# A change to a kernel

A Trainium2 kernel in raw Bass. Each change is traced through the code before it is run; then its result is given, and at the end why.

## The inputs

From the reference program:

~~~python
D_MODEL = 1024
BATCH = 1
SEQ = 256
DEPTH = 1
HEAD_DIM = 64
Q_BLOCK = 128
N_BRANCH = 4
BRANCH_WIDTH = 256
MOBA_HEADS = 4
MOBA_BLOCK = 256
MOBA_TOPK = 3
DIFF_HEADS = 4
DIFF_QK_DIM = 32
DIFF_V_DIM = 2 * DIFF_QK_DIM
SB_HEADS = 4
SWA_Q_HEADS = 4
SWA_KV_HEADS = 2
SWA_WINDOW = 128
REL_BUCKETS = 32
REL_MAX_DIST = 128
N_BIAS_HEADS = MOBA_HEADS + DIFF_HEADS + SWA_Q_HEADS
N_GROUPS = 4
EXPERTS_PER_GROUP = 8
N_EXPERTS = N_GROUPS * EXPERTS_PER_GROUP
EXPERT_TOPK = 2
D_EXPERT = 512
MOE_BLOCK = 128
NORM_EPS = 1e-6
MOBA_COLS = 3 * MOBA_HEADS * HEAD_DIM
DIFF_COLS = DIFF_HEADS * (4 * DIFF_QK_DIM + DIFF_V_DIM)
SB_COLS = 3 * SB_HEADS * HEAD_DIM
SWA_COLS = (SWA_Q_HEADS + 2 * SWA_KV_HEADS) * HEAD_DIM
IN_COLS = MOBA_COLS + DIFF_COLS + SB_COLS + SWA_COLS
kernel_name = "hybrid_gated_moba_diff_stickbreak_swa_hmoe"
_drawn_inputs = setup_inputs
def setup_inputs(seed: int = 0) -> dict:
    key = jax.random.key(seed)
    ks = jax.random.split(key, 24)
    def nrm(k, shape, scale):
        return jax.random.normal(k, shape, jnp.float32) * scale
    return {
        "x": nrm(ks[0], (BATCH, SEQ, D_MODEL), 1.0),
        "rel_bias": nrm(ks[1], (REL_BUCKETS, N_BIAS_HEADS), 0.5),
        "g_mix": 1.0 + nrm(ks[2], (DEPTH, D_MODEL), 0.02),
        "w_in": nrm(ks[3], (DEPTH, D_MODEL, IN_COLS), D_MODEL ** -0.5),
        "diff_lq1": nrm(ks[4], (DEPTH, DIFF_QK_DIM), 0.1),
        "diff_lk1": nrm(ks[5], (DEPTH, DIFF_QK_DIM), 0.1),
        "diff_lq2": nrm(ks[6], (DEPTH, DIFF_QK_DIM), 0.1),
        "diff_lk2": nrm(ks[7], (DEPTH, DIFF_QK_DIM), 0.1),
        "diff_subln": 1.0 + nrm(ks[8], (DEPTH, DIFF_V_DIM), 0.02),
        "swa_sinks": nrm(ks[9], (DEPTH, SWA_Q_HEADS), 1.0),
        "w_gate": nrm(ks[10], (DEPTH, N_BRANCH, D_MODEL, D_MODEL), D_MODEL ** -0.5),
        "w_br": nrm(ks[11], (DEPTH, N_BRANCH, BRANCH_WIDTH, D_MODEL), BRANCH_WIDTH ** -0.5),
        "w_o": nrm(ks[12], (DEPTH, D_MODEL, D_MODEL), D_MODEL ** -0.5),
        "g_ffn": 1.0 + nrm(ks[13], (DEPTH, D_MODEL), 0.02),
        "w_route_group": nrm(ks[14], (DEPTH, D_MODEL, N_GROUPS), D_MODEL ** -0.5),
        "b_route_group": nrm(ks[15], (DEPTH, N_GROUPS), 0.01),
        "w_route_expert": nrm(ks[16], (DEPTH, D_MODEL, N_EXPERTS), D_MODEL ** -0.5),
        "b_route_expert": nrm(ks[17], (DEPTH, N_EXPERTS), 0.01),
        "w1": nrm(ks[18], (DEPTH, N_EXPERTS, D_MODEL, D_EXPERT), D_MODEL ** -0.5),
        "w3": nrm(ks[19], (DEPTH, N_EXPERTS, D_MODEL, D_EXPERT), D_MODEL ** -0.5),
        "w2": nrm(ks[20], (DEPTH, N_EXPERTS, D_EXPERT, D_MODEL), D_EXPERT ** -0.5),
        "g_final": 1.0 + nrm(ks[21], (D_MODEL,), 0.02),
    }
def setup_inputs(seed=0):
    import zlib
    import numpy as np
    out = dict(_drawn_inputs(seed))
    spreads = {}
    factors = {'diff_subln': 9.782,
     'swa_sinks': 45.652,
     'b_route_group': 64.0,
     'b_route_expert': 4.767,
     'g_final': 7.523,
     'g_ffn': 3.242}
    for name, (base, spread) in spreads.items():
        noise = np.random.default_rng([zlib.crc32(name.encode()), seed]).standard_normal(out[name].shape)
        drawn = base * np.exp(spread * noise) if base else spread * noise
        out[name] = jnp.asarray(drawn.astype(out[name].dtype))
    for name, factor in factors.items():
        out[name] = (out[name] * factor).astype(out[name].dtype)
    return out
~~~

## The kernel

This version passes the check below. Parts that the changes do not touch are left out, as marked.

~~~python
from contextlib import ExitStack
import concourse.bass as bass
from concourse import mybir
F32 = mybir.dt.float32
F32R = mybir.dt.float32r
BF16 = mybir.dt.bfloat16
I32 = mybir.dt.int32
ALU = mybir.AluOpType
ACT = mybir.ActivationFunctionType
AX = mybir.AxisListType.X
P = 128
TOK = 256
NT = TOK // P
D = 1024
KD = D // P
HD = 64
EPS = 1e-6
BANK = 512
NEG = 1.0e30
C_ID, C_SLOT, C_IOTA = 0, 128, 192
C_GE, C_ONE, C_DIAG, C_W = 232, 360, 488, 872
CAP = 64
NG, EPG = 4, 8
NE = NG * EPG
DE = 512
CE = DE // P
PAIRS = NE // 2
BLOCKS = TOK // CAP
UNIT = 4096
# ... lines 30 to 36 stand in the diff
LOOPS = 2
LAST_PIECES = ((0, 0, 0, 0, 4), (0, 0, 0, 4, 8),
               (0, 2, 0, 0, 2), (0, 2, 0, 2, 4), (0, 2, 0, 4, 6), (0, 2, 0, 6, 7), (0, 2, 0, 7, 8),
               (0, 4, 0, 0, 2), (0, 4, 0, 2, 4), (0, 4, 1, 0, 2), (0, 4, 1, 2, 3), (0, 4, 1, 3, 4))
PIECED = 1
LAST_COLS = (slice(0, BANK), slice(BANK, BANK + TOK), slice(BANK + TOK, D))
MAP = 3 * P
TILE_COLS = [(0, P), (P, MAP)]
# ... lines 45 to 53 left out
def projection_blocks():
    s64, s32 = HD ** -0.5, 32 ** -0.5
# ... lines 56 to 66 left out
def hybrid_decoder_layer(nc, a, out):
# ... lines 68 to 70 left out
    for b in range(1, 4):
        stream += [("gate", b, 0), ("br", b - 1, 0), ("gate", b, 1)]
    stream += [("br", 3, 0), ("wo", 0, 0), ("wo", 1, 0)]
    slot_uses = [sum(u % RING1 == s for u in range(len(stream))) for s in range(RING)]
    slot_uses = [n if k < RING1 else 0 for k, n in enumerate(slot_uses)]
    where = {x: u for u, x in enumerate(stream)}
    split = [x for x in stream if x[0] != "br"]
    with ExitStack() as ctx:
        at = [16512]
        def place(name, shape, dt=F32, offset=None):
            size = 2 if dt == BF16 else 4
            for n in shape[1:]:
                size *= n
            if offset is None:
                offset = at[0]
                at[0] += (size + 31) // 32 * 32
# ... lines 87 to 96 left out
        sub = place("sub", [P, HD])
# ... lines 98 to 113 left out
        hidT = place("hidT", [P, CE, P], offset=hT_at + 4 * D + 4 * DE)
# ... lines 115 to 125 left out
        warm = scalars[:, 2:3]
# ... lines 127 to 134 left out
        ring_at = 229344 - RING * UNIT * 4
        units = [place(f"unit{s}", [P, UNIT], offset=ring_at + 4 * UNIT * ((s + 3) % RING)) for s in range(RING)]
# ... lines 137 to 142 left out
        xg = place("xg", [P, NT, D], offset=ring_at + 4 * UNIT * 9)
# ... lines 144 to 152 left out
        head_squares = place("head_squares", [P, 2, TOK], offset=oT_at)
# ... lines 154 to 173 left out
        remainder = [place(f"remainder{i}", [P, KD, HD]) for i in range(2)]
# ... lines 175 to 186 left out
        flag = place("flag", [P, 1], I32)
# ... lines 188 to 197 left out
        assert at[0] <= sig_at + 8 * KD * HD
# ... lines 199 to 211 left out
        gate = place("gate", [P, NT, NE], offset=hT_at + 4 * D)
        assert after_split <= ring_at
        unused = place("unused", [P, NT, BANK], offset=ring_at + 4 * UNIT * 7)
        dram_vec = nc.dram_tensor("dram_vec", (12, MAP), F32, kind="Internal").ap()
        ident = cst[:, C_ID:C_ID + P]
        at_or_after = cst[:, C_GE:C_GE + P]
        ones = cst[:, C_ONE:C_ONE + P]
        slot_no = cst[:, C_SLOT:C_SLOT + CAP]
# ... lines 220 to 226 stand in the diff
        s_last = [sem(f"s_last{i}") for i in range(len(LAST_PIECES))]
        first_pieces = (s["first_half"], s["piece1"], s["piece2"])
        def split_count(xi, k):
            return 4 + 2 * (xi - 1) + k // 4 + 1 if xi else k // 2 + 1
        def parts(xi, piece):
            u = where[split[xi]]
            size = 4 if xi else 2
            ks = slice(size * piece, size * piece + size)
            cols = slice(BANK - TOK, BANK) if split[xi] == ("in", 5, 0) else slice(0, BANK)
# ... lines 236 to 244 left out
        def high_part(act, xi, piece):
            if xi == 0 and piece < 3:
                act.wait_ge(first_pieces[piece], 16)
            elif xi == 1 and piece == 0:
# ... lines 249 to 251 left out
            if split[xi] == ("in", 4, 0):
                act.wait_ge(s["queries"], 16 * 3)
            elif split[xi] == ("in", 5, 0):
                act.wait_ge(s["queries_two"], 16 * 2)
            part_free(act, xi)
            w, hi, lo = parts(xi, piece)
            nc.scalar.activation(hi, w, ACT.Copy).then_inc(s["high"], 1)
        def low_part(eng, ops, xi, piece):
            eng.wait_ge(s["high"], split_count(xi, (4 if xi else 2) * piece))
            w, hi, lo = parts(xi, piece)
            ops.tensor_tensor(lo, w, hi.bitcast(F32), ALU.subtract).then_inc(s["low"], 1)
        def branch_parts(b):
            u = where[("br", b, 0)]
# ... lines 265 to 269 left out
        main, over = moe_sems("moe"), moe_sems("over")
        s_over_unit = [sem(f"s_over_matrix{i}") for i in range(PAIR_UNITS // 2)]
        s_over_slot = sem("s_over_slot")
        def arrived(eng, unit):
            eng.wait_ge(s_unit[unit % RING1], 16 * (unit // RING1 + 1))
        def turn_of(n):
            return n if n < ONCE else n - 1
        def slot_of(n):
            return RING if n == ONCE else EXPERT_SLOTS[turn_of(n) % RING]
        def occupant_ahead(n):
            return n - RING - 1 if n - RING - 1 < ONCE else n - RING
        def unit_value(n, i=0):
            if n == ONCE:
                return 16
            k = slot_of(n)
            first = EXPERT_SLOTS.index(k)
            return i * (16 * PAIR_UNITS * STEP // RING) + 16 * (slot_uses[k] + (turn_of(n) - first) // RING + 1)
        def free_of(n, i=0):
            p, r = divmod(n, PAIR_UNITS)
            p = i * STEP + p
            return ((main["A"], p + 1), (main["B"], p + 1), (main["Y"], 2 * p + 2))[r // 2]
        def expert_source(r, expert):
            w = (a["w1"], a["w3"], a["w2"])[r // 2]
            e = expert + r % 2
            rows = CE if r >= 4 else KD
            return w[0, bass.ds(e, 1)].rearrange("e (p k) n -> p (e k) n", p=P, k=rows)
        def unit_view(k, r):
            return units[k][:].rearrange("p (k n) -> p k n", k=(CE if r >= 4 else KD))
# ... lines 298 to 302 left out
        def quarter(i):
            t, n = QUARTERS[i]
            return t, slice(n * BANK, (n + 1) * BANK), slice(n * HD, (n + 1) * HD)
# ... lines 306 to 313 left out
        def _(sp):
# ... lines 315 to 325 left out
            def small_loads():
# ... lines 327 to 333 left out
                sp.dma_start(cst[:, C_GE:], a["constants"][:, C_GE:]).then_inc(s["tri"], 16)
            def released(u):
# ... lines 336 to 338 left out
                elif kind == "gate":
                    sp.wait_ge(s["gate"], 4 * i + 2 * n + 2)
                elif kind == "br":
                    sp.wait_ge(s["br"], 4 * i + 4)
                else:
                    sp.wait_ge(s["wo"], 2 + 2 * i)
            def load_expert_unit(n, i=0, loop=False):
                if n <= RING and not loop:
                    k = slot_of(n)
                    if n == ONCE:
                        sp.wait_ge(s["absorbed"], 1)
                        sp.wait_ge(s["squared2"], 2 * NT)
                        sp.wait_ge(s["remains"], 2 * NT)
                    elif k < RING1:
                        released(max(u for u in range(len(stream)) if u % RING1 == k))
                    elif k < RING1 + 2:
                        sp.wait_ge(s["wo"], 2 + 2 * (k - RING1))
                    elif k == RING1 + 2:
                        sp.wait_ge(s["br"], 16)
                    elif k == RING1 + 3:
                        sp.wait_ge(s["sread"], 8)
                    else:
                        sp.wait_ge(s["pv"], 16)
                else:
                    sp.wait_ge(*free_of(occupant_ahead(n), i))
                p, r = divmod(n, PAIR_UNITS)
                sp.dma_start(unit_view(slot_of(n), r), expert_source(r, (i * STEP + p) * 2)).then_inc(s_unit[slot_of(n)], 16)
            w_in = a["w_in"][0].rearrange("(p k) n -> p k n", k=KD)
            w_o = a["w_o"][0].rearrange("(p k) n -> p k n", k=KD)
            for u, (kind, i, n) in enumerate(stream):
# ... lines 369 to 371 left out
                if kind == "in":
                    dst = dst[:].rearrange("p (k n) -> p k n", k=KD)
                    src = w_in[:, :, BANK * i:min(BANK * (i + 1), 2816)]
                    if i >= 4:
                        heads, done = (((0, 2), s["queries"]), ((1, 3), s["queries_two"]))[i - 4]
                        at_col = (MAP, TOK)[i - 4]
                        for nth, head in enumerate(heads):
                            to = dst[:, :, at_col + nth * HD:at_col + (nth + 1) * HD]
                            from_col = BANK * 4 + TOK + head * HD
                            sp.dma_start(to, w_in[:, :, from_col:from_col + HD]).then_inc(done, 16)
                        if i == 4:
                            sp.dma_start(dst[:, :, TOK:MAP], w_in[:, :, 2816 - P:2816]).then_inc(done, 16)
                            src, dst = src[:, :, 0:TOK], dst[:, :, 0:TOK]
                        else:
                            src, dst = src[:, :, 0:P], dst[:, :, MAP:BANK]
                elif kind == "gate":
                    src = a["w_gate"][0, i].rearrange("(p k) n -> p k n", k=KD)[:, :, BANK * n:BANK * (n + 1)]
                    dst = dst[:].rearrange("p (k n) -> p k n", k=KD)
                elif kind == "br":
                    src = a["w_br"][0, i].rearrange("(c p) n -> p c n", p=P)
                    dst = dst[:, 0:2 * D].rearrange("p (c n) -> p c n", c=2)
                else:
                    src = w_o[:, :, BANK * i:BANK * (i + 1)]
                    dst = dst[:].rearrange("p (k n) -> p k n", k=KD)
                if u == 0:
                    for piece, done in enumerate(first_pieces):
                        ks = slice(2 * piece, 2 * piece + 2)
                        sp.dma_start(dst[:, ks, :], src[:, ks, :]).then_inc(done, 16)
                    dst, src = dst[:, 6:, :], src[:, 6:, :]
                if u == 1:
                    sp.dma_start(dst[:, 0:4, :], src[:, 0:4, :]).then_inc(s["second_half"], 16)
                    dst, src = dst[:, 4:, :], src[:, 4:, :]
                sp.dma_start(dst, src).then_inc(s_unit[u % RING1], 16)
# ... lines 405 to 408 left out
                if u == 14:
                    load_expert_unit(0)
            for n in range(1, HALVED[0]):
                if n != ONCE:
                    load_expert_unit(n)
            for half in range(2):
                for n in HALVED:
                    if half == 0:
                        sp.wait_ge(s["wo_rows"], 1)
                    else:
                        sp.wait_ge(s["wo"], 2 * NT)
                    p, r = divmod(n, PAIR_UNITS)
                    size = (CE if r >= 4 else KD) // 2
                    rows = (slice(None), slice(size * half, size * half + size), slice(None))
# ... lines 423 to 441 stand in the diff
                    load_expert_unit(n, i, loop=True)
            count = PAIRS * PAIR_UNITS
            for n in range(head + LOOPS * span, count - PIECED * PAIR_UNITS):
                load_expert_unit(n)
            sp.wait_ge(s["pos"], 1)
            sp.dma_start(gfin[:], a["g_final"].partition_broadcast(P)).then_inc(s["late"], 16)
            for i, (before_last, r, n_half, k0, k1) in enumerate(LAST_PIECES):
                cols = slice(None) if n_half == 2 else slice(n_half * BANK, (n_half + 1) * BANK)
                n0 = count - (before_last + 1) * PAIR_UNITS + r
                for n in (n0, n0 + 1):
                    sp.wait_ge(*free_of(occupant_ahead(n)))
                    dst, src = unit_view(slot_of(n), r), expert_source(r, PAIRS * 2 - 2 - 2 * before_last + n % 2)
                    sp.dma_start(dst[:, k0:k1, cols], src[:, k0:k1, cols]).then_inc(s_last[i], 16)
            sp.wait_ge(s["flag"], 1)
            crowded = sp.value_load(flag[0:1, 0:1])
            with sp.If(crowded > CAP):
                sp.wait_ge(main["Y"], 2 * PAIRS)
                with sp.Fori(0, BLOCKS - 1) as b:
                    with sp.Fori(0, PAIRS) as p:
                        sp.wait_ge(over["comb"], b * PAIRS + p + 1)
                        for r in range(PAIR_UNITS):
                            sp.dma_start(unit_view(r, r), expert_source(r, p * 2)).then_inc(s_over_unit[r // 2], 16)
                sp.wait_ge(over["comb"], (BLOCKS - 1) * PAIRS + 1)
            for t, n, ready, count in ((0, 1, s["scaled"], 1), (1, 0, s["half1"], 1), (1, 1, s["scaled"], 2), (0, 0, s["half0"], 1)):
                sp.wait_ge(ready, count)
                cols = slice(n * BANK, (n + 1) * BANK)
                sp.dma_start(out[0, t * P:(t + 1) * P, cols], xg[:, t, cols]).then_inc(s["stored"], 16)
            sp.wait_ge(s["stored"], 16 * 2 * NT)
        @block.gpsimd
        def _(pool):
            pool.wait_ge(s["dvec"], 1)
            pool.dma_start(dram_vec, dvec[:]).then_inc(s["scratch"], 16)
# ... lines 474 to 479 stand in the diff
            nc.gpsimd.tensor_tensor(remainder[1][:], x[:, t, cols].rearrange("p (q k) -> p k q", k=KD), hk_1[:, t, :, qs],
                                    ALU.subtract).then_inc(s["remains"], 1)
            pool.wait_ge(s["xg"], 1)
            pool.wait_ge(s["rs"], NT + 1)
            nc.gpsimd.tensor_scalar(xg[:, 0, 0:BANK], xg[:, 0, 0:BANK], rs[:, 0:1], None, ALU.mult).then_inc(s["half0"], 1)
        @block.scalar
        def _(act):
            chain = [0]
            def link(ins):
                chain[0] += 1
                ins.then_inc(s["chain_a"], 1)
                act.wait_ge(s["chain_a"], chain[0])
            def root(n, src, scale, dst, done):
                act.wait_ge(s["sums"], n)
                nc.scalar.activation(dst, src, ACT.Sqrt, bias=eps, scale=scale).then_inc(done, 1)
            act.wait_ge(s["warm"], 3)
            link(nc.scalar.activation(warm, warm, ACT.Sqrt))
            root(1, ss[:, 0:1], 1.0 / D, rs[:, 0:1], s["rms"])
# ... lines 498 to 500 left out
            nc.scalar.activation(rs[:, 1:2], ss4[:, 1, 0:1], ACT.Sqrt, bias=ss4[:, 1, 1:2], scale=1.0 / D).then_inc(s["rms"], 1)
# ... lines 502 to 519 left out
            for u in range(6):
                for i in range(ends[u - 1] if u else 0, ends[u]):
                    if i % 2 == 0:
                        act.wait_ge(s["proj"], i + 1)
                        dst, src, scale = block_out(i)
                        nc.scalar.activation(dst, src, ACT.Copy, scale=scale).then_inc(s["projA"], 1)
# ... lines 526 to 530 left out
            def exponentials(st):
                b, h = divmod(st, 4)
# ... lines 533 to 559 left out
            def turned_high(b, c=1):
                act.wait_ge(s["oTps"], halves_turned(b, c))
                if b >= 1:
                    act.wait_ge(s["br"], 4 * b)
                if b == D_:
                    nc.scalar.activation(oT_hi[:, c, :], turned_part(b, c), ACT.Copy).then_inc(s["oTh"], 1)
                else:
                    nc.scalar.activation(oT_hi[:].rearrange("p c t -> p (c t)"), bank[7][:], ACT.Copy).then_inc(s["oTh"], 1)
            exponentials(0)
            for st in range(16):
                b, h = divmod(st, 4)
# ... lines 571 to 585 left out
                if st % 4 == 1:
                    u, w, hi, lo = branch_parts(st // 4)
                    arrived(act, u)
                    nc.scalar.activation(hi, w, ACT.Copy).then_inc(s["brh"], 1)
                if st == 15:
                    turned_high(D_, 0)
                n, t = divmod(h, 2)
                act.wait_ge(s["gate"], st + 1)
                if b >= 1:
                    act.wait_ge(s["mrg"], 4 * (b - 1) + h + 1)
# ... lines 596 to 602 stand in the diff
            turned_high(D_, 1)
            for half in range(2):
                high_part(act, 15, half)
            for j in range(4):
                t, i = divmod(j, 2)
                act.wait_ge(s["mTps"], j + 1)
                nc.scalar.activation(hT_hi[:, 4 * i:4 * i + 4, t * P:(t + 1) * P],
                                     bank[j][:].rearrange("p (k t) -> p k t", k=4), ACT.Copy, scale=0.5).then_inc(s["mTh"], 1)
            link(nc.scalar.activation(warm, unit1, ACT.Sqrt))
            def first_part(i):
                t, cols, qs = quarter(i)
# ... lines 614 to 616 left out
            def second_part(i):
                t, cols, qs = quarter(i)
# ... lines 619 to 621 left out
            def row_squares(i):
                t, cols, qs = quarter(i)
                act.wait_ge(s["x1"], i + 1)
                nc.scalar.activation(hk_2[:, t, :, qs], x[:, t, cols].rearrange("p (k q) -> p k q", q=HD), ACT.Square,
                                     accum_out=ss4[:, t, i // NT:i // NT + 1]).then_inc(s["squared2"], 1)
            def second_norm(t):
                act.wait_ge(s["squared2"], NT + t + 1)
                act.wait_ge(s["sums"], 2)
                nc.scalar.activation(rs[:, t:t + 1], ss4[:, t, 1:2], ACT.Sqrt, bias=ss[:, t:t + 1],
                                     scale=1.0 / D).then_inc(s["rms"], 1)
# ... lines 632 to 649 left out
            def experts(z, p, first=False, last=False):
# ... lines 651 to 655 left out
                if last:
                    link(nc.scalar.activation(warm, warm, ACT.Sqrt))
# ... lines 658 to 684 left out
            act.wait_ge(s["flag"], 1)
            crowded = act.value_load(flag[0:1, 0:1])
# ... lines 687 to 693 left out
            with act.If(crowded > CAP):
# ... lines 695 to 700 left out
                first_half_squared(s["redo"])
                nc.scalar.activation(warm, warm, ACT.Sqrt).then_inc(s["table_back"], 1)
                act.wait_ge(s["table_back"], 1)
            for t in range(NT):
# ... lines 705 to 709 left out
                nc.scalar.activation(rs[:, t:t + 1], ss4[:, t, 1:2], ACT.Sqrt, bias=ss[:, t:t + 1],
                                     scale=1.0 / D).then_inc(s["rms"], 1)
            act.wait_ge(s["rs"], NT + 2)
            nc.scalar.activation(xg[:, 1, 0:BANK], xg[:, 1, 0:BANK], ACT.Copy, scale=rs[:, 1:2]).then_inc(s["half1"], 1)
        @block.vector
        def _(dve):
            chain = [0]
            def link(ins):
                chain[0] += 1
                ins.then_inc(s["chain_d"], 1)
                dve.wait_ge(s["chain_d"], chain[0])
# ... lines 721 to 724 left out
            for tile, value in ((eps, EPS), (unit1, 1.0), (warm, 1.0)):
                nc.vector.memset(tile, value).then_inc(s["warm"], 1)
# ... lines 727 to 730 left out
            dve.wait_ge(s["rms"], 1)
            link(nc.vector.reciprocal(rs[:, 0:1], rs[:, 0:1]))
            normalise(0, slice(0, KD), s["hk"])
# ... lines 734 to 737 left out
            dve.wait_ge(s["rms"], 2)
            link(nc.vector.reciprocal(rs[:, 1:2], rs[:, 1:2]))
            for half in range(2):
                normalise(1, slice(4 * half, 4 * half + 4), s["hk"])
# ... lines 742 to 751 left out
            def bias_vectors():
                dve.wait_ge(s["small"], 16 * 9)
                dve.wait_ge(s["table"], 1)
                nc.vector.tensor_tensor(dvec[:], bank[7][0:12, 0:MAP], bmask[:], ALU.add).then_inc(s["dvec"], 1)
            def constants():
                dve.wait_ge(s["tri"], 16)
# ... lines 758 to 767 left out
            def block_out(i):
                unit, col, kind, to, scale = blocks[i]
                if kind == "T":
                    return qk_rows_of(to), bank[i % 8][:, 0:TOK], scale
                wide = V_WIDE[to[0]]
                return vv[:, to[1], V_AT[to[0]]:V_AT[to[0]] + wide], bank[i % 8][:, 0:wide], scale
            for u in range(6):
                for i in range(ends[u - 1] if u else 0, ends[u]):
                    if i % 2:
# ... lines 777 to 784 stand in the diff
                    constants()
                elif u == 3:
                    weight_of_difference()
            dve.wait_ge(s["biasT"], 32)
            def biased(par, mp, src, table):
                for t, (c0, c1) in enumerate(TILE_COLS):
                    table_of = bias_ab[:, table, :] if table < 8 else bias_d[:, table - 8, :]
                    keys = table_of[:, 127::-1] if t == 0 else table_of[:, 255::-1]
                    last = nc.vector.tensor_tensor_reduce(out=prob[par][:, mp, c0:c1], in0=src[:, c0:c1], in1=keys,
# ... lines 794 to 796 left out
            def front(st):
                b, h = divmod(st, 4)
# ... lines 799 to 805 left out
                elif b == C_BR:
# ... lines 807 to 837 left out
            def head_output(st):
                b, h = divmod(st, 4)
                par = st % 2
                if b in (A_, D_):
# ... lines 842 to 846 left out
                    for t in range(NT):
                        last = nc.vector.tensor_scalar(o[:, t, h * HD:(h + 1) * HD], bank[3][:, t * HD:(t + 1) * HD],
                                                       lsum[:, par, 0, t:t + 1], None, ALU.mult)
                else:
                    dve.wait_ge(s["pv"], st + 1)
                    last = nc.vector.tensor_copy(o[:, :, h * HD:(h + 1) * HD],
                                                 bank[3][:, 0:P].rearrange("p (t d) -> p t d", t=NT))
                last.then_inc(s["oev"], 1)
# ... lines 855 to 863 stand in the diff
                link(nc.vector.reciprocal(rms, rms))
                link(nc.vector.tensor_tensor(heads, heads, rms.unsqueeze(2).broadcast_to([P, 8, HD]), ALU.mult))
                nc.vector.tensor_tensor(heads, heads, sub[:].unsqueeze(1).broadcast_to([P, 8, HD]),
                                        ALU.mult).then_inc(s["ob"], 1)
            def turned(b, c=1):
                dve.wait_ge(s["oTh"], halves_turned(b, c))
                if b == D_:
                    nc.vector.tensor_tensor(oT_lo[:, c, :], turned_part(b, c), oT_hi[:, c, :].bitcast(F32),
# ... lines 872 to 876 left out
            def merge(b, j):
                n, t = divmod(LAST_ORDER[j] if b == D_ else j, 2)
                cols = slice(n * BANK, (n + 1) * BANK)
                chunk = sig[:, t, cols]
                dve.wait_ge(s["br"], 4 * b + j + 1)
# ... lines 882 to 891 left out
            for st in range(16):
                b, h = divmod(st, 4)
# ... lines 894 to 904 left out
                if st % 4 == 2:
                    u, w, hi, lo = branch_parts(st // 4)
                    dve.wait_ge(s["brh"], st // 4 + 1)
                    nc.vector.tensor_tensor(lo, w, hi.bitcast(F32), ALU.subtract).then_inc(s["brl"], 1)
# ... lines 909 to 921 left out
                elif st < 15:
                    low_part(dve, nc.vector, 7 + st // 2, st % 2)
            def merged_low(t):
                for i in range(2):
                    dve.wait_ge(s["mTh"], 2 * t + i + 1)
                    ks, rows = slice(4 * i, 4 * i + 4), slice(t * P, (t + 1) * P)
# ... lines 928 to 939 left out
            def add_product(t, n):
                dve.wait_ge(s["wo"], 2 * n + t + 1)
                cols = slice(n * BANK, (n + 1) * BANK)
                return nc.vector.tensor_tensor(x[:, t, cols], x[:, t, cols], bank[4 + 2 * t + n][:], ALU.add)
            V = nc.vector
            def remain(i):
                t, cols, qs = quarter(i)
# ... lines 947 to 949 left out
            def third_part(i):
                t, cols, qs = quarter(i)
# ... lines 952 to 954 left out
            def weighted_turned(t, i):
                dve.wait_ge(s["h2ps"], TURNED[t, i])
                ks = slice(4 * i, 4 * i + 4)
                V.tensor_tensor(h2T[t][:, ks, 0:P], bank[2 * t + i][:].rearrange("p (k t) -> p k t", k=4),
                                gffn_rows[:, ks].unsqueeze(2).broadcast_to([P, 4, P]), ALU.mult).then_inc(s["h2T"], 1)
            def second_norm(t):
                dve.wait_ge(s["rms"], NT + t + 1)
# ... lines 962 to 1021 left out
            dve.wait_ge(s["pos"], 1)
# ... lines 1023 to 1038 left out
            def turned_picks(z, p, first=False, to=pickT):
                dve.wait_ge(z["STp"], p + 1)
                if not first:
                    dve.wait_ge(z["hid"], p)
                    if to is pickT:
# ... lines 1044 to 1060 left out
            def hidden(z, p, first=False, last=False):
# ... lines 1062 to 1070 left out
                for half, done in enumerate((s["last_half"], z["hid"])):
                    of = lambda ap: ap.rearrange("p (q c) -> p q c", c=CE)[:, :, 2 * half:2 * half + 2]
                    V.scalar_tensor_tensor(out=of(hid[:]), in0=of(sg[:]), scalar=slot_gate[:], in1=of(bank[5][:]),
                                           op0=ALU.mult, op1=ALU.mult).then_inc(done, 1)
            def outputs(z, p, first=False):
                if not first:
                    dve.wait_ge(z["comb"], p)
                for n in range(2):
                    dve.wait_ge(z["yh"], 2 * p + n + 1)
                    cols = slice(n * BANK, (n + 1) * BANK)
# ... lines 1081 to 1093 left out
            V.tensor_copy(flag[:], most[:]).then_inc(s["flag"], 1)
# ... lines 1095 to 1121 left out
            dve.wait_ge(s["flag"], 1)
            crowded = dve.value_load(flag[0:1, 0:1])
            experts(PAIRS - 1, last=True)
            def first_half_weighted(squared, done):
                for t in range(NT):
                    dve.wait_ge(squared, t + 1)
                    V.tensor_tensor(xg[:, t, 0:BANK], bank[2 * t][:], gfin[:, 0:BANK], ALU.mult).then_inc(done, 1)
            dve.wait_ge(main["comb"], PAIRS - 1)
            for piece, cols in enumerate(LAST_COLS):
# ... lines 1131 to 1133 left out
                if piece == 0:
                    dve.wait_ge(s["late"], 16)
                    dve.wait_ge(s["total"], NT)
                    first_half_weighted(s["squared"], s["xg"])
            with dve.If(crowded > CAP):
# ... lines 1139 to 1152 left out
                first_half_weighted(s["redo"], s["rewritten"])
                dve.wait_ge(s["rewritten"], NT)
            dve.wait_ge(s["squared"], NT)
            V.tensor_scalar(ss[:], ss4[:, :, 0], 1.0 / D, EPS, ALU.mult, ALU.add).then_inc(s["sums"], 1)
            for t in range(NT):
                dve.wait_ge(s["rms"], 2 * NT + t + 1)
# ... lines 1159 to 1161 left out
                V.scalar_tensor_tensor(out=xg[:, t, BANK:], in0=bank[2 * t + 1][:], scalar=rs[:, t:t + 1], in1=gfin[:, BANK:],
                                       op0=ALU.mult, op1=ALU.mult).then_inc(s["scaled"], 1)
        @block.tensor
        def _(pe):
# ... lines 1166 to 1186 left out
            def operands(i, k):
                u, col, kind, to, scale = blocks[i]
                hi, lo = high[u % 2], low[u % RING1]
                if kind == "T":
                    c = slice(col, col + P)
                    return bank[i % 8][:, 0:TOK], (hi[:, k, c], lo[:, k, c]), (hT_hi[:, k, :], hT_lo[:, k, :])
                rows, wide = slice(to[1] * P, (to[1] + 1) * P), V_WIDE[to[0]]
                c = slice(col, col + wide)
# ... lines 1195 to 1201 left out
            for quarter in range(4):
                ks = range(2 * quarter, 2 * quarter + 2)
                pe.wait_ge(s["hTh"], quarter + 1)
                pe.wait_ge(s["high"], split_count(0, 2 * quarter))
# ... lines 1206 to 1209 left out
                pe.wait_ge(s["low"], split_count(0, 2 * quarter))
# ... lines 1211 to 1214 left out
                pe.wait_ge(s["hTl"], quarter + 1)
                for i in range(ends[0]):
# ... lines 1217 to 1219 left out
                    if quarter == 3:
                        last.then_inc(s["proj"], 1)
            for i in range(ends[0], len(blocks)):
                if i == 6:
                    pe.wait_ge(s["small"], 16 * 9)
                    mm(bank[7][0:12, 0:MAP], relb[:], onehot[:], start=True, stop=True).then_inc(s["table"], 1)
# ... lines 1226 to 1234 left out
            def qk_rows(b, h):
                half = slice((h % 2) * HD, (h % 2) * HD + HD)
                if b == A_:
                    return [(QK["Aq"] + h // 2, QK["Ak"] + h // 2, half)]
                if b == B_:
                    rows = slice(32 * h, 32 * h + 32)
# ... lines 1241 to 1243 left out
                return [(QK["Dq"] + h % 2, QK["Dk"], slice((h // 2) * HD, (h // 2) * HD + HD))]
            def scores(st):
                b, h = divmod(st, 4)
# ... lines 1247 to 1258 left out
            def scores_of_two(st):
                b, h = divmod(st, 4)
                if st >= 1:
                    pe.wait_ge(s["sread"], st)
                for t in range(NT):
                    for head in range(2):
                        qb, kb, r = qk_rows(b, h + head)[0]
                        dst, c0, c1 = bank[head], *TILE_COLS[t]
                        rows = slice(t * P, (t + 1) * P)
# ... lines 1268 to 1280 left out
            def gate_half(st, half):
                b, h = divmod(st, 4)
                n, t = divmod(h, 2)
# ... lines 1284 to 1288 left out
                rows = slice(t * P, (t + 1) * P)
# ... lines 1290 to 1307 left out
            def values(st):
                b, h = divmod(st, 4)
                pe.wait_ge(s["pt"], st + 1)
                if st >= 1:
                    pe.wait_ge(s["oev"], st)
                c = V_AT[b] + (h if b != D_ else h // 2) * HD
                mm(bank[3][:, 0:HD], pT[:, 0:P], vv[:, 0, c:c + HD], start=True, stop=True)
                mm(bank[3][:, HD:2 * HD], pT[:, P:TOK], vv[:, 0, c:c + HD], start=True, stop=False)
                mm(bank[3][:, HD:2 * HD], pT[:, TOK:MAP], vv[:, 1, c:c + HD], start=False, stop=True).then_inc(s["pv"], 1)
            def turn(b, halves=range(2)):
                if b == B_:
                    pe.wait_ge(s["ob"], 1)
                pe.wait_ge(s["oev"], 4 * b + 2 * halves[-1] + 2)
                if b == D_:
                    pe.wait_ge(s["sread"], 16)
                elif b >= 1:
# ... lines 1324 to 1328 left out
            def branch(b, j, halves=range(2)):
                n, t = divmod(LAST_ORDER[j] if b == D_ else j, 2)
                u, w, hi, lo = branch_parts(b)
                pe.wait_ge(s["brl"], b + 1)
                pe.wait_ge(s["oTs"], halves_turned(b, halves[-1]))
                if b == D_ and j >= 2:
                    pe.wait_ge((s["pt"], s["oev"])[j % 2], 16)
                elif 4 * b + j >= 2:
                    pe.wait_ge(s["mrg"], 4 * b + j - 1)
                rows, cols = slice(t * P, (t + 1) * P), slice(n * BANK, (n + 1) * BANK)
# ... lines 1339 to 1341 left out
                if c == 1:
                    last.then_inc(s["br"], 1)
# ... lines 1344 to 1347 left out
            for st in range(16):
                b, h = divmod(st, 4)
# ... lines 1350 to 1382 left out
            def out_product(t, n, ks=range(KD)):
                xi = split.index(("wo", n, 0))
                hi, lo = high[xi % 2], low[where[split[xi]] % RING1]
                rows = slice(t * P, (t + 1) * P)
# ... lines 1387 to 1393 left out
                elif (t, n) == (1, 1) and ks[-1] == 3:
                    last.then_inc(s["wo_rows"], 1)
# ... lines 1396 to 1431 left out
            last.then_inc(s["absorbed"], 1)
# ... lines 1433 to 1440 left out
            mm(bank[5][:, 2 * NE:3 * NE], ones_bf[:], asg[:, 1, :], start=False, stop=True).then_inc(s["pos"], 1)
# ... lines 1442 to 1444 left out
            def gather_half(z, p, half):
                for k in range(4 * half, 4 * half + 4):
                    c = (k % 4) * P
                    for t in range(NT):
                        for i, part in enumerate((hk_1, hk_2, hk_3)):
                            last = mm(bank[6 + half][:, c:c + P], part[:, t, k, :], pick[:, t, :],
                                      start=(t == 0 and i == 0), stop=(t == NT - 1 and i == 2))
                last.then_inc(z["gat"], 1)
            def gather(z, p, half, first=False):
                if half == 0:
                    pe.wait_ge(z["P"], p + 1)
# ... lines 1456 to 1462 stand in the diff
                    if k % 4 == 0:
                        pe.wait_ge(z["xT"], 2 * p + 1 + k // 4)
                    here(2 * w, k)
                    for g in range(2):
# ... lines 1467 to 1474 stand in the diff
                for c in range(CE):
                    c_th = hid[:].rearrange("p (q c) -> p c q", c=CE)[:, c, :]
                    last = nc.tensor.transpose(bank[4][:, c * P:(c + 1) * P], c_th, ident)
                last.then_inc(z["hTp"], 1)
            def turn_half(z, p, half):
                pe.wait_ge(*((z["hid"], p + 1) if half else (s["last_half"], 1)))
                for c in range(2):
                    c_th = hid[:].rearrange("p (q c) -> p c q", c=CE)[:, 2 * half + c, :]
# ... lines 1483 to 1491 left out
            def down_last(z, p, slots, here, piece, cs):
                cols = LAST_COLS[piece]
                for c in cs:
                    here(4, (piece > 0) * CE + c)
                    for g in range(2):
                        rhs = units[slots[4 + g]][:].rearrange("p (c n) -> p c n", c=CE)
                        last = mm(last_bank(piece)[g * CAP:(g + 1) * CAP, :], hidT[:, c, g * CAP:(g + 1) * CAP],
                                  rhs[:, c, cols], start=(c == 0), stop=(c == CE - 1))
                if c == CE - 1:
                    last.then_inc(z["Y"], 1)
            def combine_last(z, p, piece):
                cols = LAST_COLS[piece]
                pe.wait_ge((z["y0"], z["y1"], z["y1"])[piece], p + max(piece, 1))
                for t in range(NT):
# ... lines 1506 to 1514 stand in the diff
                        pe.wait_ge(z["xT"], 2 * p + 3 + n)
                    here(4, step)
                    for g in range(2):
                        rhs = units[slots[4 + g]][:].rearrange("p (c n) -> p c n", c=CE)
                        last = mm(bank[6 + n][g * CAP:(g + 1) * CAP, :], hidT[:, c, g * CAP:(g + 1) * CAP],
# ... lines 1520 to 1525 stand in the diff
                    pe.wait_ge((z["y0"], z["y1"])[n], p + 1)
                    cols = slice(n * BANK, (n + 1) * BANK)
                    for t in range(NT):
                        mm(bank[2 * t + n][:], pickT[:, t, :], y_hi[:, cols], start=False, stop=False, skip_group_check=True)
                        last = mm(bank[2 * t + n][:], pickT[:, t, :], y_lo[:, cols], start=False, stop=False,
                                  skip_group_check=True)
                if n == 1:
                    last.then_inc(z["comb"], 1)
            def experts(p, base, i=0, first=False, before_last=None):
                n0 = base * PAIR_UNITS
                slots = [slot_of(n0 + r) for r in range(PAIR_UNITS)]
                def here(r, step):
                    if before_last is not None:
                        for piece, (pair, matrix, n_half, k0, k1) in enumerate(LAST_PIECES):
                            if pair == before_last and r == matrix and step == CE * (n_half % 2) + k0:
                                pe.wait_ge(s_last[piece], 32)
                    elif step == 0:
                        for q in (r, r + 1):
# ... lines 1544 to 1561 stand in the diff
                    combine(main, p - 1, [0])
                    up(1, main, p, slots, here)
                    turn_half(main, p, 0)
                    combine(main, p - 1, [1])
                    turn_half(main, p, 1)
                    pe.wait_ge(s["last_half"], 3)
                    pe.wait_ge(main["gs"], p + 1)
                    down_last(main, p, slots, here, 0, range(2))
                    pe.wait_ge(main["hT"], p + 1)
                    down_last(main, p, slots, here, 0, range(2, CE))
                    down_last(main, p, slots, here, 1, range(2))
                    down_last(main, p, slots, here, 2, range(2))
                    pe.wait_ge(main["ST"], p + 1)
                    combine_last(main, p, 0)
                    down_last(main, p, slots, here, 1, range(2, CE - 1))
                    down_last(main, p, slots, here, 2, range(2, CE - 1))
                    down_last(main, p, slots, here, 1, range(CE - 1, CE))
                    down_last(main, p, slots, here, 2, range(CE - 1, CE))
# ... lines 1580 to 1583 left out
            pe.wait_ge(s["flag"], 1)
# ... lines 1585 to 1589 left out
            for p in range(PEEL + LOOPS * STEP, PAIRS):
                experts(p, p, before_last=(PAIRS - 1 - p if p >= PAIRS - PIECED else None))
            crowded = pe.value_load(flag[0:1, 0:1])
            with pe.If(crowded > CAP):
                pe.wait_ge(s["total"], 3 * NT)
                pe.wait_ge(s["squared"], NT)
                pe.wait_ge(s["xg"], NT)
                pe.nop().then_inc(over["comb"], 1)
                with pe.Fori(0, BLOCKS - 1) as b:
                    with pe.Fori(0, PAIRS) as p:
                        q = b * PAIRS + p
                        slots = list(range(PAIR_UNITS))
                        def here(r, step):
                            if step == 0:
# ... lines 1604 to 1609 left out
                        for w in range(2):
                            up(w, over, q, slots, here, first=True)
                        turn_hidden(over, q)
                        down(over, q, slots, here, fresh=False)
# ... lines 1614 to 1654 left out
~~~

## The check

Each version is built for the chip and then run in the instruction-level simulator with its race detector on. The run must end, and the outputs must be finite and agree with the reference within bounds. A version can fail by a data race, a semaphore race, a deadlock, NaN or inf, wrong values, a read of memory that it has not written, or a refusal by the build. The simulator fills memory that was never written with NaN and refuses most reads of bytes that still belong to an earlier tile.

## Change 1, to the kernel above

~~~diff
--- before.py
+++ after.py
@@ -30,7 +30,8 @@
 RING, RING1 = 10, 5
 EXPERT_SLOTS = (8, 0, 9, 1, 2, 7, 3, 5, 4, 6)
 HALVED = (9, 10)
-ONCE = 3
+ONCE = 5
+IN_PARTS = range(11, 18)
 PAIR_UNITS = 6
 PEEL = 2
 STEP = 5
@@ -220,7 +221,7 @@
         names = """cst small wr late scratch biasT hk tr1 dvec lamx lame proj projA projD scores sread norm probs
             maps logs ptps dd pt gate tanh pv oev bsq brms ob oTps oTs br mrg first_half bf x1 piece1 piece2 second_half row_sum queries_two squared
             half0 half1 last_half scaled rs h2T parts1 remains parts2 parts3 squared2 total mTps mTh mTl hTh hTl high low wo h2ps lg_ps eg sums e2 asg
-            pos flag redo rewritten table_back stored warm table tri absorbed oTh brh brl xg quarter_up wo_rows halved early queries chain_a chain_d rms"""
+            pos flag redo rewritten table_back stored warm table tri absorbed oTh brh brl xg part_read wo_rows halved early queries chain_a chain_d rms"""
         s = {n: sem("s_" + n) for n in names.split()}
         s_x = [sem(f"s_rows{t}") for t in range(NT)]
         s_unit = [sem(f"s_unit{i}") for i in range(RING + 1)]
@@ -423,19 +424,21 @@
                     dst, src = unit_view(slot_of(n), r)[rows], expert_source(r, 2 * p)[rows]
                     sp.dma_start(dst, src).then_inc(s_unit[slot_of(n)] if half else s["halved"], 16)
             load_expert_unit(ONCE)
+            def load_part(n, i, parts, read):
+                sp.wait_ge(*(free_of(occupant_ahead(n)) if i == parts - 1 else (s["part_read"], read)))
+                p, r = divmod(n, PAIR_UNITS)
+                size = (CE if r >= 4 else KD) // parts
+                part = (slice(None), slice(size * i, size * i + size), slice(None))
+                dst, src = unit_view(slot_of(n), r)[part], expert_source(r, 2 * p)[part]
+                sp.dma_start(dst, src).then_inc(s_unit[slot_of(n)] if i == parts - 1 else s["early"], 16)
             for quarter in range(4):
-                for n in (RING + 1, RING + 2):
-                    if quarter < 3:
-                        sp.wait_ge(s["quarter_up"], quarter + 1)
-                    else:
-                        sp.wait_ge(*free_of(occupant_ahead(n)))
-                    p, r = divmod(n, PAIR_UNITS)
-                    size = (CE if r >= 4 else KD) // 4
-                    part = (slice(None), slice(size * quarter, size * quarter + size), slice(None))
-                    dst, src = unit_view(slot_of(n), r)[part], expert_source(r, 2 * p)[part]
-                    sp.dma_start(dst, src).then_inc(s["early"] if quarter < 3 else s_unit[slot_of(n)], 16)
-            load_expert_unit(RING + 3)
-            head = RING + 4
+                for n in (11, 12):
+                    load_part(n, quarter, 4, quarter + 1)
+            for units_of, read in (((13, 14), 4), ((15,), 5), ((16, 17), 6)):
+                for half in range(2):
+                    for n in units_of:
+                        load_part(n, half, 2, read)
+            head = IN_PARTS[-1] + 1
             span = STEP * PAIR_UNITS
             with sp.Fori(0, LOOPS) as i:
                 for n in range(head, head + span):
@@ -474,6 +477,11 @@
             pool.wait_ge(s["scratch"], 16)
             pool.dma_start(bias_ab[:], bass.AP(dram_vec.tensor, 0, [[1, P], [MAP, 8], [1, TOK]])).then_inc(s["biasT"], 16)
             pool.dma_start(bias_d[:], bass.AP(dram_vec.tensor, 8 * MAP, [[1, P], [MAP, 4], [1, TOK]])).then_inc(s["biasT"], 16)
+            pool.wait_ge(s["oev"], 8)
+            pool.wait_ge(s["br"], 4)
+            heads = o[:].rearrange("p t (h d) -> p (t h) d", d=HD)
+            nc.gpsimd.tensor_tensor(head_squares[:].rearrange("p c (g d) -> p (c g) d", d=HD), heads, heads,
+                                    ALU.mult).then_inc(s["bsq"], 1)
             t, cols, qs = quarter(3)
             pool.wait_ge(s["parts1"], 4)
             pool.wait_ge(s["parts3"], 2)
@@ -596,7 +604,7 @@
                 nc.scalar.activation(sig[:, t, n * BANK:(n + 1) * BANK], bank[4 + st % 2][:], ACT.Tanh,
                                      scale=0.5).then_inc(s["tanh"], 1)
                 if st == 7:
-                    act.wait_ge(s["bsq"], 1)
+                    act.wait_ge(s["bsq"], 2)
                     nc.scalar.activation(lsum[:].rearrange("p a b t -> p (a b t)"), lsum[:].rearrange("p a b t -> p (a b t)"),
                                          ACT.Sqrt, bias=eps, scale=1.0 / HD).then_inc(s["brms"], 1)
                     link(nc.scalar.activation(warm, unit1, ACT.Exp))
@@ -777,8 +785,8 @@
                         dve.wait_ge(s["proj"], i + 1)
                         dst, src, scale = block_out(i)
                         nc.vector.tensor_scalar(dst, src, scale, None, ALU.mult).then_inc(s["projD"], 1)
-                    if i == 5:
-                        bias_vectors()
+                if u == 0:
+                    bias_vectors()
                 for half in range(2 if u < 5 else 0):
                     low_part(dve, nc.vector, u + 2, half)
                 if u == 2:
@@ -855,9 +863,8 @@
             heads = o[:].rearrange("p t (h d) -> p (t h) d", d=HD)
             rms = lsum[:].rearrange("p a b t -> p (a b t)")
             def head_squares_summed():
-                dve.wait_ge(s["oev"], 8)
+                dve.wait_ge(s["bsq"], 1)
                 sq = head_squares[:].rearrange("p c (g d) -> p (c g) d", d=HD)
-                link(nc.vector.tensor_tensor(sq, heads, heads, ALU.mult))
                 nc.vector.tensor_reduce(rms, sq, AX, ALU.add).then_inc(s["bsq"], 1)
             def head_norms_end():
                 dve.wait_ge(s["brms"], 1)
@@ -1456,7 +1463,7 @@
                     if not first:
                         pe.wait_ge(z["gs"], p)
                 gather_half(z, p, half)
-            def up(w, z, p, slots, here, first=False):
+            def up(w, z, p, slots, here, first=False, reads=()):
                 if not first:
                     pe.wait_ge((z["hT"], z["ST"])[w], p)
                 for k in range(KD):
@@ -1467,8 +1474,8 @@
                         rhs = units[slots[2 * w + g]][:].rearrange("p (k n) -> p k n", k=KD)[:, k, :]
                         last = mm(bank[4 + w][g * CAP:(g + 1) * CAP, :], xT[:, k, g * CAP:(g + 1) * CAP], rhs,
                                   start=(k == 0), stop=(k == KD - 1))
-                    if k in (1, 3, 5) and w == 0 and z is main and first:
-                        last.then_inc(s["quarter_up"], 1)
+                    if k in reads:
+                        last.then_inc(s["part_read"], 1)
                 last.then_inc((z["A"], z["B"])[w], 1)
             def turn_hidden(z, p):
                 pe.wait_ge(z["hid"], p + 1)
@@ -1506,9 +1513,9 @@
                     mm(banked(2 * t, cols), last_pickT[:, t, :], y_hi[:, cols], start=False, stop=False, skip_group_check=True)
                     mm(banked(2 * t, cols), last_pickT[:, t, :], y_lo[:, cols], start=False, stop=True,
                        skip_group_check=True).then_inc(s["total"], 1)
-            def down(z, p, slots, here, fresh=True, by_rows=False):
+            def down(z, p, slots, here, fresh=True, by_halves=False):
                 pe.wait_ge(z["hT"], p + 1)
-                steps = [n * CE + c for c in range(CE) for n in range(2)] if by_rows else range(2 * CE)
+                steps = (0, 1, CE, CE + 1, 2, 3, CE + 2, CE + 3) if by_halves else range(2 * CE)
                 for step in steps:
                     n, c = divmod(step, CE)
                     if c == 0 and fresh:
@@ -1520,6 +1527,8 @@
                                   rhs[:, c, n * BANK:(n + 1) * BANK], start=(c == 0), stop=(c == CE - 1))
                     if c == CE - 1:
                         last.then_inc(z["Y"], 1)
+                    elif by_halves and step == CE + 1:
+                        last.then_inc(s["part_read"], 1)
             def combine(z, p, halves=range(2)):
                 pe.wait_ge(z["ST"], p + 1)
                 for n in halves:
@@ -1544,18 +1553,19 @@
                             pe.wait_ge(s_unit[slots[q]], unit_value(n0 + q, i))
                             if n0 + q in HALVED:
                                 pe.wait_ge(s["halved"], 32)
-                            if n0 + q in (RING + 1, RING + 2):
-                                pe.wait_ge(s["early"], 96)
-                up(0, main, p, slots, here, first)
+                            if n0 + q in IN_PARTS:
+                                pe.wait_ge(s["early"], 16 * (2 * 3 + 2 + 1 + 2))
+                reads = {0: ((1, 3, 5), (3,)), 1: ((3,), ())}.get(base, ((), ()))
+                up(0, main, p, slots, here, first, reads[0])
                 if before_last != 0:
                     if not first:
                         combine(main, p - 1)
                     turn_picks(main, p)
-                    up(1, main, p, slots, here, first)
+                    up(1, main, p, slots, here, first, reads[1])
                     gather(main, p + 1, 0)
                     turn_hidden(main, p)
                     gather(main, p + 1, 1)
-                    down(main, p, slots, here, by_rows=before_last is not None)
+                    down(main, p, slots, here, by_halves=base == 0)
                 else:
                     pe.wait_ge(main["y0"], p)
                     turn_picks(main, p)
~~~

### Trace

1. Hunks in order.
 - `ONCE` 3→5 and a new `IN_PARTS` of 11..17: the unit-to-slot map.
 - Semaphore `quarter_up` becomes `part_read`.
 - SP: `load_part` loads units 11, 12 in quarters and 13..17 in halves; `head` goes 14→18.
 - Pool: gains the square of `o` into `head_squares`, increments `bsq`.
 - ACT: waits `bsq` 2 instead of 1.
 - DVE: `bias_vectors()` moves from after block 5 to the end of `u == 0`.
 - DVE: `head_squares_summed` loses its multiply and waits `bsq` 1.
 - PE `up`: takes `reads`. PE `down`: `by_rows` becomes `by_halves`, with a `part_read` increment. `here`: the `early` wait covers `IN_PARTS`.

2. Slot map. Turns are n for n<5 and n-1 above 5. Units 0..4 take slots 8,0,9,1,2; unit 5 takes slot 10; 6..10 take 7,3,5,4,6. Only 3, 4 and 5 moved. `occupant_ahead` gives 11→0, 12→1, 13→2, 14→3, 15→4, and then 16→6, 17→7 because 5 is not below 5. Slots agree: unit 15 has turn 14, index 4, slot 2, as unit 4 has; unit 16 has turn 15, index 5, slot 7, as unit 6 has. Unit 5 is never an occupant, so nothing overwrites it through the ring.

3. Unit 5 in slot 10 is a w2 unit, 4 rows of 1024, which is 4096 elements like the w3 unit it replaces. It is loaded by `load_expert_unit(ONCE)` after `absorbed`, `squared2` and `remains`, and the range loop skips it by `if n != ONCE`. Its last read moves from `up(1)` to `down` of pair 0. The placement of slot 10's unit is left out, so what else might share those bytes between those two points is not visible. The printed gates cover the earlier owners; no printed line writes into it later.

4. Do part boundaries match what PE has read?
 - Unit 11 is r=5, CE/4 = 1 row of 1024 per part; unit 12 is r=0, 2 rows of 512. Both are 1024 elements. Occupants 0 and 1 are w1, whose k=0,1 rows are 1024 elements. `reads[0]` is (1,3,5), giving `part_read` 1, 2, 3 after both g.
 - Units 13, 14 halves are 4 rows of 512 = 2048 elements. Occupants 2, 3 are w3, read by `up(1)`; k=3 gives `part_read` 4.
 - Unit 15 half is 2048 elements; occupant 4 is w2, so c=0,1 over all 1024 columns. Steps 0, 1, 4, 5 precede the increment at `step == CE + 1`, giving 5.
 - Units 16, 17 halves are 2 rows of 1024 = 2048; occupants 6, 7 are w1 of pair 1, k=0..3, giving 6.
 Last parts wait `free_of`: A 1, B 1, Y 2, A 2. All match. The Trainium skill's TensorE page states matmuls complete in program order, so `part_read` counts in this order, from one engine only.

5. `early`: units 11, 12 give 3 each, the other five give 1 each: 11 increments, 176. The constant `16 * (2 * 3 + 2 + 1 + 2)` is 176, the whole total, so no partial sum from overlapping DMAs can meet it. Each unit still adds 16 once to its `s_unit`, as `unit_value` expects.

6. Does the `early` wait form a cycle? Its first use is unit 11, q=5 of pair 1, at `here(4, 0)` in `down` of pair 1. It needs the first halves of 16 and 17, which need `part_read` 6 from `up(0)` of pair 1, already issued. SP in between waits B 1, `part_read` 5, Y 2 and `part_read` 6, all before that `down`. After it SP waits only A 2 for the second halves. Pair 1 itself reads 6..10, loaded before the parts. No cycle.

7. Loop counts. SP loads 18..47, 48..77, then 78..89, then the pieces 90..95. PE's loop consumes 12..41 and 42..71. A shift of 30 units is three turns of ten slots, 48 counts, as `unit_value` has. Base 2 repeats the `early` wait on trip two, already met. `reads` is keyed on bases 0 and 1, which `PEEL = 2` keeps out of the loop's bases.

8. `down` of pair 0 in order 0,1,4,5,2,3,6,7. Bank 6 and bank 7 groups are interleaved; the Trainium skill's PSUM page scopes `first_mm` clearing to one bank, and the two g write different quadrants. Each group begins at c=0 and ends at c=3; Y rises at steps 3 and 7, so Y 2 means all reads are done. The reader of bank 6 after Y 1 meets PE in bank 7 only.
 The wait `xT` 4 now comes before Y 1. Could the second xT copy stand behind the Y 1 evacuation on its engine? Gather half 1 is issued before `down`, so its input does not need Y, but the copy's position on its engine is left out. That remains a small risk.

9. Pool multiply: `o` and `head_squares` are SBUF fp32, two tensor inputs, legal on GpSimd. Reads of `o` follow `oev` 8, that is head 7's write. `head_squares` overlays `oT_at`; its last readers are the branch 0 matmuls, closed by `br` 4. The next writer there, the turn of branch 1, waits `ob`, which follows DVE's reduce. The in-place rewrite of `heads` follows `bsq`. `bsq` goes 1 by Pool, then 2 by DVE after waiting 1, so no two increments compete; ACT waits 2.

10. Cycle through Pool? It needs `br` 4. `branch(0, 3)` waits `mrg` 2, hence DVE's merge of j=1, and ACT at st 7 already waits `mrg` 4 before its tanh. DVE's exact call place is left out, but `oev` 8 puts it at or after head 7, and merges 0 and 1 belong to earlier trips by ACT's `4 * (b - 1) + h + 1` waits. Pool's later work (`remains`) comes much later and is only queued behind. The dropped self-wait on `oev` is implied through `bsq`.

11. `bias_vectors` now stands before `low_part` for xi=2. It waits `table`, which PE makes at `if i == 6`, after finishing blocks up to 5. `ends` is left out; that branch needs `ends[0]` at most 6. If blocks 4 and 5 belong to unit 1, PE needs the low parts of xi=1. The loop makes xi = u+2 only, so xi=0 and 1 are made ahead of it. Banks 4 and 5 need no eviction by DVE later in program order, as bank reuse starts at block 8. Bank 7's table is read before block 7's eviction by DVE, as before. `small` 144 is required by PE at the same place; its SP issue place is left out.

12. Weighing. The counts, slots, part boundaries and `bsq` handover all agree. The riskiest new access is the half load of unit 15 over unit 4, closed by `elif by_halves and step == CE + 1`. What stays open is order in omitted lines (slot 10's longer life, xT copy, `small`), none showing a fault. The forecast is a pass.

Verdict before the run: it passes the check (chance of passing: 80 in 100).

### Result

The version passed the check.

## Why change 1 passed

A near version failed with a data race:

~~~text
RaceCondition: Single-core race (core 0)
WRITE(head_squares_117) without proper synchronization with prior op READ(oT_hi_115) which is PE instruction #841, but this WRITE is only synchronized with PE instructions through #839.
Prior Instruction I-3398 :  PE Matmult out=[dt.float32@bank7_set:[[512, 128], [1, 512]]] in=[dt.float32r@br_low4_100_set+512:[[2048, 128], [1, 512]], dt.float32r@oT_hi_115_set+128:[[512, 128], [1, 128]]] start_tensor_calc=False stop_tensor_calc=False tile_size=(128, 128) tile_position=(0, 0) 
[cut]
~~~

From that version to this one:

~~~diff
--- before.py
+++ after.py
@@ -479,4 +479,5 @@
             pool.dma_start(bias_d[:], bass.AP(dram_vec.tensor, 8 * MAP, [[1, P], [MAP, 4], [1, TOK]])).then_inc(s["biasT"], 16)
             pool.wait_ge(s["oev"], 8)
+            pool.wait_ge(s["br"], 4)
             heads = o[:].rearrange("p t (h d) -> p (t h) d", d=HD)
             nc.gpsimd.tensor_tensor(head_squares[:].rearrange("p c (g d) -> p (c g) d", d=HD), heads, heads,
~~~

The Pool multiply writes `head_squares`, placed at `offset=oT_at`. The near version's message shows those bytes overlapping `oT_hi`, which PE reads for the branch products. The near version waited only for `s["oev"]` 8, which reports that head outputs are written into `o`. That covers the multiply's inputs, not the old readers of its destination.

The message names the pair: the write is ordered with PE through #839, while Matmult #841 still reads `oT_hi`. Its operands start at +128 in `oT_hi` and +512 in `br_low4`, with output in bank 7. That fits t = 1, n = 1, so likely `branch(0, 3)`, the last product of branch 0.

`pool.wait_ge(s["br"], 4)` closes it. In `branch`, `if c == 1: last.then_inc(s["br"], 1)` rides on the product's last matmul, and the Trainium skill's TensorE page says matmuls complete in program order. Count 4 therefore covers every branch 0 read. The rule comes from the message and the code: a write into overlaid bytes must be ordered after their last reader.

In the earlier kernel DVE did this multiply, also after only `oev` 8. Likely its own queue protected it, since `merge` waits `s["br"], 4 * b + j + 1` there; the call places are left out. Moving the work to Pool lost that.

The trace in hindsight. The forecast was right. One sentence of step 9 is inexact: the turn of branch 1 runs on PE, which writes PSUM only. The next writer of `oT_hi` is ACT's `turned_high`, which waits `oTps` and so comes after that turn and its `ob` wait; the order that step 9 claims still holds. Step 9 decided it: it named the `oT_at` overlay, took the branch 0 matmuls as its last readers and closed them with `br` 4, the very line the near version lacked. The numbers recount: 3 + 3 + 5 = 11 `early` increments make 176, and `part_read` runs 1 to 6 in issue order.

Steps 3, 8, 10 and 11 rested partly on left-out lines: slot 10's placement, the xT copy, DVE's call places, and `ends` with the `small` loads. The pass settles these for the simulator, race detector on; the chip is not run.

To carry over. When an operation moves to another engine and writes into overlaid memory, check that the new queue waits for the last readers of the old contents, as well as for the producers of its inputs; the old engine's earlier waits do not move with it.
